# A change to a kernel

A Trainium2 kernel in Tile. Each change is traced through the code before it is run; then its result is given, and at the end why.

## The inputs

From the reference program:

~~~python
D_MODEL = 1024
BATCH = 1
SEQ = 1024
DEPTH = 1
D_CONV = D_MODEL // 2
D_POOL = D_MODEL // 2
D_SC = D_MODEL // 2
CONV_A_K = 31
SC_K = 3
POOL_WINDOWS = (2, 4, 8, 16)
N_POOL_GROUPS = len(POOL_WINDOWS)
POOL_GROUP_DIM = D_POOL // N_POOL_GROUPS
POOL_OUT_DIM = D_MODEL // N_POOL_GROUPS
MAX_WINDOW = max(POOL_WINDOWS)
N_BRANCH = 3
PROJ_SPLITS = (D_CONV, 2 * D_CONV, 2 * D_CONV + D_POOL, 2 * D_CONV + D_POOL + D_SC,
               2 * D_CONV + D_POOL + 2 * D_SC, 2 * D_CONV + D_POOL + 3 * D_SC)
D_IN_PROJ = 2 * D_CONV + D_POOL + 3 * D_SC + N_BRANCH * D_MODEL
N_MEM = 256
XATTN_HEADS = 4
XATTN_HEAD_DIM = D_MODEL // XATTN_HEADS
MOE_GROUPS = 4
EXPERTS_PER_GROUP = 4
N_EXPERTS = MOE_GROUPS * EXPERTS_PER_GROUP
EXPERT_TOP_K = 2
D_EXPERT = D_MODEL // 4
EPS = 1e-6
kernel_name = "hybrid_gated_conv_pool_shortconv_hiermoe"
~~~

The reference program's inputs, by name, type and shape:

~~~text
x: float32 [1, 1024, 1024]
mem: float32 [1, 256, 1024]
norm_mix_g: float32 [1, 1024]
w_in: float32 [1, 1024, 6144]
conv_a_w: float32 [1, 31, 512]
conv_a_b: float32 [1, 512]
ln_a_g: float32 [1, 512]
ln_a_b: float32 [1, 512]
w_a_out: float32 [1, 512, 1024]
w_pool_grp: float32 [1, 4, 128, 256]
pool_scale: float32 [1, 1024]
conv_c_w: float32 [1, 3, 512]
w_c_out: float32 [1, 512, 1024]
w_o: float32 [1, 1024, 1024]
norm_x_g: float32 [1, 1024]
norm_mem_g: float32 [1, 1024]
w_xq: float32 [1, 1024, 1024]
w_xkv: float32 [1, 1024, 2048]
w_xo: float32 [1, 1024, 1024]
norm_ffn_g: float32 [1, 1024]
w_rg: float32 [1, 1024, 4]
b_rg: float32 [1, 4]
w_re: float32 [1, 1024, 16]
b_re: float32 [1, 16]
w_e_gate: float32 [1, 16, 1024, 256]
w_e_up: float32 [1, 16, 1024, 256]
w_e_down: float32 [1, 16, 256, 1024]
norm_f_g: float32 [1024]
~~~

## The kernel

This version passes the check below. Parts that the changes do not touch are left out, as marked.

~~~python
from contextlib import ExitStack
import concourse.bass as bass
import concourse.tile as tile
from concourse import mybir
from concourse.bass import ds
from concourse.masks import make_identity
from concourse._compat import with_exitstack
F32 = mybir.dt.float32
F32R = mybir.dt.float32r
BF16 = mybir.dt.bfloat16
I32 = mybir.dt.int32
AF = mybir.ActivationFunctionType
OP = mybir.AluOpType
AX = mybir.AxisListType
PSUM = bass.MemoryType.PSUM
DRAM = bass.MemoryType.DRAM
P = 128
H = P // 2
D = 1024
S = 1024
KD = D // P
NT = S // P
NMEM = 256
NH = 4
NE = 16
TAPS = 31
PADA = TAPS - 1
PADP = 16
EPS = 1e-6
BIG = 1e30
NBLK = S // P
ORDER = [0, 4, 8, 12, 1, 5, 9, 13, 2, 6, 10, 14, 3, 7, 11, 15]
NF = 13
NB_MORE = NF * (NBLK - 2) + (NE - NF) * NBLK
CW = {}
# ... lines 36 to 40 left out
NCOL = _off
class Split:
    def __init__(self, hi, lo):
        self.hi = hi
        self.lo = lo
    def __getitem__(self, i):
        return Split(self.hi[i], self.lo[i])
def mm3(nc, outs, lhs, rhs, first, last):
    for o, r in zip(outs, rhs):
        nc.tensor.matmul(o, lhsT=lhs.hi, rhs=r.hi, start=first, stop=False)
    for o, r in zip(outs, rhs):
        nc.tensor.matmul(o, lhsT=lhs.hi, rhs=r.lo, start=False, stop=False)
    for o, r in zip(outs, rhs):
        nc.tensor.matmul(o, lhsT=lhs.lo, rhs=r.hi, start=False, stop=last)
class Stream:
    def __init__(self, nc, raw_pool, raw_tag, rings, items, queue):
        self.nc = nc
        self.raws_of = lambda i: (raw_pool, raw_tag, 3)
        self.units_of = lambda i: (nc.scalar, nc.vector)
        self.rings = rings
        self.rings_of = lambda i: self.rings[i % len(self.rings)]
        self.items = items
        self.queue = queue
        self.raw = {}
        self.got = {}
        self.n_dma = 0
        self.n_split = 0
    def load_to(self, n):
        n = min(n, len(self.items))
        while self.n_dma < n:
# ... lines 71 to 73 left out
            if isinstance(r, tuple):
                pool, tag, nb = r
                r = pool.tile([P, D], F32, tag=tag, bufs=nb, name=f"raw{i}")
# ... lines 77 to 80 left out
    def split_to(self, n):
# ... lines 82 to 84 left out
        while self.n_split < n:
            i = self.n_split
            pool, th, tl, nb = self.rings_of(i)
            hi = pool.tile([P, D], F32R, tag=th, bufs=nb, name=f"wh{i}")
            lo = pool.tile([P, D], F32R, tag=tl, bufs=nb, name=f"wl{i}")
# ... lines 90 to 106 left out
    def get(self, i):
        self.split_to(i + 1)
        return self.got[i]
@with_exitstack
def kernel_body(ctx: ExitStack, tc: tile.TileContext, x, mem, rows, cols, w_in, w_ac,
# ... lines 112 to 114 left out
    pe, act, dve, pool_e = nc.tensor, nc.scalar, nc.vector, nc.gpsimd
    dram = ctx.enter_context(tc.tile_pool(name="dram", bufs=1, space=DRAM))
    kv_d = dram.tile([4, P, D], F32, name="kv_d")
    x1_d = dram.tile([S, D], F32, name="x1_d")
    t_d = dram.tile([S + P, D], F32, name="t_d")
    x2_d = dram.tile([S + P, D], F32, name="x2_d")
    blk_d = dram.tile([NB_MORE * P + P, 2], I32, name="blk_d")
    row_d = dram.tile([NB_MORE * P, 6], I32, name="row_d")
    const = ctx.enter_context(tc.tile_pool(name="const", bufs=1))
    psums = ctx.enter_context(ExitStack())
    acc = psums.enter_context(tc.tile_pool(name="acc", bufs=3, space=PSUM))
    sm = psums.enter_context(tc.tile_pool(name="sm", bufs=2, space=PSUM))
    small = ctx.enter_context(tc.tile_pool(name="small", bufs=2))
    minus_half = small.tile([P, 2 * NT], F32, tag="mh", bufs=1, name="minus_half")
    def acc_tile(name):
        t = acc.tile([P, D], F32, tag="acc", name=name)
        return t
    def halves(ap):
        return [ap[:, 0:512], ap[:, 512:1024]]
    ident = const.tile([P, P], F32, name="ident")
    colt = const.tile([P, NCOL + 1], F32, name="colt")
    onesm = const.tile([P, P], F32, name="onesm")
    epst = colt[:, NCOL:NCOL + 1]
    ident2 = colt[:, 0:H]
    def col(name, i=0):
        c = CW[name] + i
        return colt[:, c:c + 1]
    def rstd_of(ss, name, n=1, y=None, base=EPS):
        pool = small if y is None else mo
        v = pool.tile([P, NT], F32, tag="v", bufs=2, name=f"v_{name}")[:, :n]
        if y is None:
            y = pool.tile([P, NT], F32, tag="y", bufs=2, name=f"y_{name}")[:, :n]
        pool_e.tensor_scalar(v, ss, 1.0 / D, base, op0=OP.mult, op1=OP.add)
        pool_e.tensor_tensor(y, v, minus_half[:, :n], op=OP.pow)
        return y
    def sumsq(src, junk, name):
        ss = small.tile([P, 1], F32, tag="ss", name=f"ss_{name}")
        act.activation(junk, src, AF.Square, accum_out=ss)
        return ss
    def transposes(src, name, n=8):
        ps = acc_tile(f"tr_{name}")
        for k in range(n):
            pe.transpose(ps[:, k * P:(k + 1) * P], src[:, k * P:(k + 1) * P], ident)
        return ps
    def split_into(dst, src):
        act.copy(dst.hi, src)
        dve.tensor_tensor(dst.lo, src, dst.hi.bitcast(F32), op=OP.subtract)
    def chan_of(j):
        return merged[:, :, j * P:(j + 1) * P]
    def k8(ap):
        return ap.rearrange("p (k c) -> p k c", k=8)
    mix = ExitStack()
    hpool = mix.enter_context(tc.tile_pool(name="hpool", bufs=1, reuse_waits="tile"))
    hT = Split(hpool.tile([P, KD, S], F32R, name="hTh"), hpool.tile([P, KD, S], F32R, name="hTl"))
    wpool = mix.enter_context(tc.tile_pool(name="wpool", bufs=3, reuse_waits="tile"))
    pre = ExitStack()
    pp = pre.enter_context(tc.tile_pool(name="pp", bufs=1, reuse_waits="tile"))
    memT = Split(pp.tile([P, KD, NMEM], F32R, name="memTh"), pp.tile([P, KD, NMEM], F32R, name="memTl"))
    g_mix = pp.tile([P, D], F32, name="g_mix")
    xr = {}
    def load_rows(key, src, queue):
        t = pp.tile([P, D], F32, tag="xr", bufs=5, name=f"xr_{key}")
        xr[key] = t
        queue.dma_start(t, src)
    def x_load(i):
        load_rows(i, x[i * P:(i + 1) * P, :], nc.sync)
# ... lines 181 to 196 left out
    junk = pp.tile([P, D], F32, name="junk")
# ... lines 198 to 200 left out
    def prep_square(key, b, i, n):
        if i == 0:
            sums[b] = small.tile([P, n], F32, tag="ssb", name=f"ssb{b}")
        act.activation(junk, xr[key], AF.Square, accum_out=sums[b][:, i:i + 1])
    def prep_rstd(b, n):
        rstds[b] = rstd_of(sums[b], b, n)
    def prep_scale(key, b, i, g):
        xn = pp.tile([P, D], F32, tag="xn", bufs=2, name=f"xn_{key}")
        dve.scalar_tensor_tensor(xn, xr[key], rstds[b][:, i:i + 1], g, op0=OP.mult, op1=OP.mult)
        xn_of[key] = xn
    def prep_tr(key):
        xn_of[key] = transposes(xn_of[key], key)
    def prep_ev(key, dst):
        split_into(dst, k8(xn_of.pop(key)))
    mps = [acc_tile(f"tr_m{h}") for h in range(2)]
    for i in range(2):
# ... lines 217 to 233 left out
    st.load_to(7)
    nc.sync.dma_start(g_mix, rows[0:1, :].to_broadcast([P, D]))
    prep_rstd("m", 2)
    rbm = pp.tile([P, NMEM], F32, name="rbm")
    diag = pp.tile([P, 2, P], F32, name="diag")
    for i in range(2):
        dve.tensor_scalar(diag[:, i, :], ident, rstds["m"][:, i:i + 1], None, op0=OP.mult)
    def mem_scale():
        ps = sm.tile([P, 512], F32, tag="sm", name="rbm_ps")
        for i in range(2):
            pe.matmul(ps[:, i * P:(i + 1) * P], lhsT=onesm, rhs=diag[:, i, :], start=True, stop=True)
        act.activation(rbm, ps[:, 0:NMEM], AF.Copy, scale=512.0)
    xplan = {}
    def at(step, f):
        xplan.setdefault(step, []).append(f)
    sq_at, rstd_at, sc_at = [0, 0, 1, 1, 4, 5, 6, 7], [1, 7], [3, 4, 5, 6, 9, 10, 11, 12]
    for t in range(NT):
# ... lines 251 to 260 left out
    def xstep():
        for f in xplan.pop(xat[0], []):
            f()
        xat[0] += 1
    mst_items = []
    W_ITEM = {}
    def add_item(key, ap):
        W_ITEM[key] = len(mst_items)
        mst_items.append((ap, None))
    def add_in(ct):
        add_item(("in", ct), w_in[ct])
    T_AV, T_AG, T_U, T_CX, T_CB, T_CC, T_GA, T_GP, T_GC = 0, 4, 8, 12, 16, 20, 24, 32, 40
# ... lines 273 to 293 left out
    def kv_store(c):
        if c in kv_ev:
            nc.sync.dma_start(kv_d[c // 4], kv_ev.pop(c))
    for c in range(16):
# ... lines 298 to 304 left out
        if c == 0:
            for k in range(KD):
                pe.matmul(o, lhsT=w.hi[:, k * P:(k + 1) * P], rhs=memT.hi[:, k, :], start=k == 0, stop=False)
                pe.matmul(o, lhsT=w.hi[:, k * P:(k + 1) * P], rhs=memT.lo[:, k, :], start=False, stop=False)
            for k in range(KD):
                pe.matmul(o, lhsT=w.lo[:, k * P:(k + 1) * P], rhs=memT.hi[:, k, :], start=False, stop=k == KD - 1)
        else:
            for k in range(KD):
# ... lines 313 to 320 left out
        if c % 4 == 3:
            ev = pp.tile([P, D], F32, tag="ev", bufs=2, name=f"kvev{c}")
# ... lines 323 to 330 left out
    mg_pool = ctx.enter_context(tc.tile_pool(name="mg", bufs=1, side="right", reuse_waits="tile"))
    merged = mg_pool.tile([P, NT, D], F32, name="merged")
    apool = ExitStack()
    ap_ = apool.enter_context(tc.tile_pool(name="convp", bufs=1, side="right", reuse_waits="tile"))
    mp = mix.enter_context(tc.tile_pool(name="mp", bufs=1, reuse_waits="tile"))
    def tmp_tile(name, w=D):
        t = mp.tile([P, D + PADP], F32, tag="tmp", bufs=4, name=name)
        return t[:, :w]
# ... lines 339 to 341 left out
    def fill(n):
        for _ in range(n):
            if fillers:
                fillers.pop(0)()
    conv = [ap_.tile([P, S], F32, name=f"conv{i}") for i in range(4)]
    def queue_conv(i, glu):
        def tap0():
            dve.tensor_scalar(conv[i], glu[:, 0:S], col("conv_w", i * TAPS), col("conv_b", i),
                              op0=OP.mult, op1=OP.add)
        fillers.append(tap0)
        for k in range(1, TAPS):
            fillers.append(lambda k=k: dve.scalar_tensor_tensor(
                conv[i], glu[:, k:k + S], col("conv_w", i * TAPS + k), conv[i], op0=OP.mult, op1=OP.add))
    steps = []
    def proj(key, ev, nfill):
        def mm():
# ... lines 358 to 368 left out
            return ps
        steps.append((W_ITEM[key], mm, ev, nfill))
    sig = {}
    def ev_sig(key):
        def f(ps):
            t = tmp_tile(f"sig{key}")
            act.activation(t, ps, AF.Sigmoid)
            sig[key] = t
        return f
    def stage_a(i):
        proj(("in", T_AG + i), ev_sig(("a", i)), 5)
        def ev(ps):
            glu = ap_.tile([P, PADA + S], F32, tag="glu", bufs=2, name=f"glu{i}")
            pool_e.memset(glu[:, 0:PADA], 0.0)
            dve.tensor_tensor(glu[:, PADA:PADA + S], ps, sig.pop(("a", i)), op=OP.mult)
            queue_conv(i, glu)
        proj(("in", T_AV + i), ev, 5)
    def stage_p(g):
        w = 2 << g
        bh = mp.tile([P, S], F32R, tag="bh", bufs=4, name=f"ph{g}")
        bl = mp.tile([P, S], F32R, tag="bl", bufs=4, name=f"pl{g}")
# ... lines 390 to 412 left out
        for q in range(2):
            j = 2 * g + q
            def mm(j=j, q=q):
                wt = mst.get(W_ITEM[("pool", g)])
                ps = acc_tile(f"psp{j}")
                mm3(nc, halves(ps), wt[:, q * P:(q + 1) * P], [pooled[:, 0:512], pooled[:, 512:1024]], True, True)
                return ps
            def ev(ps, j=j):
                dve.scalar_tensor_tensor(chan_of(j), k8(ps), col("pool_s", j), k8(sig.pop(("p", j))),
                                         op0=OP.mult, op1=OP.mult)
            steps.append((W_ITEM[("pool", g)], mm, ev, 0))
    cbr = []
    def stage_c1(i):
        loc = {}
        def ev_x(ps):
            t = tmp_tile(f"cx{i}")
            act.copy(t, ps)
            loc["x"] = t
        def ev_c(ps):
            p = tmp_tile(f"cp{i}", 2 + S)
            pool_e.memset(p[:, 0:2], 0.0)
            dve.tensor_tensor(p[:, 2:2 + S], ps, loc["x"], op=OP.mult)
            c = tmp_tile(f"cc{i}")
            dve.tensor_scalar(c, p[:, 0:S], col("conv_c", 3 * i), None, op0=OP.mult)
            for k in (1, 2):
                dve.scalar_tensor_tensor(c, p[:, k:k + S], col("conv_c", 3 * i + k), c, op0=OP.mult, op1=OP.add)
            loc["c"] = c
        def ev_b(ps):
            c = loc["c"]
            dve.tensor_tensor(c, ps, c, op=OP.mult)
            b = Split(mp.tile([P, S], F32R, tag="bh", bufs=4, name=f"cbh{i}"),
                      mp.tile([P, S], F32R, tag="bl", bufs=4, name=f"cbl{i}"))
            split_into(b, c)
            cbr.append(b)
        proj(("in", T_CX + i), ev_x, 6)
        proj(("in", T_CC + i), ev_c, 3)
        proj(("in", T_CB + i), ev_b, 5)
    def stage_out(br, tg, j, bvec):
        proj(("in", tg + j), ev_sig((br, j)), 4)
        def mm():
            w = mst.get(W_ITEM[("out", br, j // 2)])
            ps = acc_tile(f"pso{br}_{j}")
            for k in range(4):
                c0 = ((j % 2) * 4 + k) * P
                mm3(nc, halves(ps), w[:, c0:c0 + P], [bvec[k][:, 0:512], bvec[k][:, 512:1024]], k == 0, k == 3)
            return ps
        def mm_halves():
            w = mst.get(W_ITEM[("out", br, j // 2)])
            pss = []
            for c0 in (0, 512):
                ps = sm.tile([P, 512], F32, tag="sm", name=f"pso{br}_{j}_{c0}")
                for k in range(4):
                    w0 = ((j % 2) * 4 + k) * P
                    mm3(nc, [ps], w[:, w0:w0 + P], [bvec[k][:, c0:c0 + 512]], k == 0, k == 3)
                pss.append(ps)
            return pss
        def ev_halves(pss):
            s = k8(sig.pop((br, j)))
            for h, ps in enumerate(pss):
                sh = s[:, 4 * h:4 * h + 4, :]
                mg = chan_of(j)[:, 4 * h:4 * h + 4, :]
                dve.tensor_tensor(sh, ps.rearrange("p (t c) -> p t c", t=4), sh, op=OP.mult)
                (pool_e if h else dve).tensor_tensor(mg, mg, sh, op=OP.add)
        if tg == T_GA and j == 7:
            steps.append((W_ITEM[("out", br, j // 2)], mm_halves, ev_halves, 0))
            return
        def ev(ps):
            s = sig.pop((br, j))
            dve.tensor_tensor(s, ps, s, op=OP.mult)
            dve.tensor_tensor(chan_of(j), chan_of(j), k8(s), op=OP.add)
        steps.append((W_ITEM[("out", br, j // 2)], mm, ev, 1))
    sbr = []
    def ln_queue():
        loc = {}
        def sum4(dst, srcs):
            dve.tensor_tensor(dst, srcs[0], srcs[1], op=OP.add)
            return [lambda s=s: dve.tensor_tensor(dst, dst, s, op=OP.add) for s in srcs[2:]]
        def f_sum():
            loc["t"] = tmp_tile("lnsum")
            dve.tensor_tensor(loc["t"], conv[0], conv[1], op=OP.add)
        def f_add(i):
            dve.tensor_tensor(loc["t"], loc["t"], conv[i], op=OP.add)
        def f_red(h, name):
            ps = sm.tile([P, 512], F32, tag="sm", name=f"{name}{h}")
            pe.matmul(ps, lhsT=onesm, rhs=loc["t"][:, h * 512:(h + 1) * 512], start=True, stop=True)
            loc[name, h] = ps
        def f_cen(i, h):
            sl = conv[i][:, h * 512:(h + 1) * 512]
            dve.tensor_tensor(sl, sl, loc["mean", h], op=OP.subtract)
        def f_sq(i):
            q = tmp_tile(f"lnsq{i}")
            act.activation(q, conv[i], AF.Square)
            if i == 0:
                loc["t"] = q
            else:
                dve.tensor_tensor(loc["t"], loc["t"], q, op=OP.add)
        def f_rstd(h):
            var = loc["var", h]
            if h == 0:
                loc["y"] = tmp_tile("lny")
            y = loc["y"][:, h * 512:(h + 1) * 512]
            act.activation(y, var, AF.Sqrt, bias=epst)
            dve.reciprocal(y, y)
        def f_newton(h):
            var = loc["var", h]
            if h == 0:
                loc["q"] = tmp_tile("lnq")
            y = loc["y"][:, h * 512:(h + 1) * 512]
            q = loc["q"][:, h * 512:(h + 1) * 512]
            for _ in range(2):
                dve.scalar_tensor_tensor(q, var, EPS, y, op0=OP.add, op1=OP.mult)
                dve.tensor_tensor(q, q, y, op=OP.mult)
                dve.tensor_scalar(q, q, -0.5, 1.5, op0=OP.mult, op1=OP.add)
                dve.tensor_tensor(y, y, q, op=OP.mult)
        def f_z(i):
            dve.tensor_tensor(conv[i], conv[i], loc["y"], op=OP.mult)
        def f_silu():
            for i in range(4):
                act.activation(conv[i], conv[i], AF.Silu, scale=col("ln_g", i), bias=col("ln_b", i))
        fillers.append(f_sum)
        fillers.append(lambda: f_add(2))
        fillers.append(lambda: f_add(3))
        for h in range(2):
            fillers.append(lambda h=h: f_red(h, "mean"))
        for i in range(4):
            for h in range(2):
                fillers.append(lambda i=i, h=h: f_cen(i, h))
        for i in range(4):
            fillers.append(lambda i=i: f_sq(i))
        for h in range(2):
            fillers.append(lambda h=h: f_red(h, "var"))
        fillers.append(lambda: (f_rstd(0), f_rstd(1)))
        for h in range(2):
            fillers.append(lambda h=h: f_newton(h))
        for i in range(4):
            fillers.append(lambda i=i: f_z(i))
        fillers.append(f_silu)
    for g in range(4):
        stage_a(g)
# ... lines 552 to 561 left out
    def split_s():
        fill(len(fillers))
        for i in range(4):
            b = Split(mp.tile([P, S], F32R, tag="bh", bufs=4, name=f"sh{i}"),
                      mp.tile([P, S], F32R, tag="bl", bufs=4, name=f"sl{i}"))
            split_into(b, conv[i])
            sbr.append(b)
    a_items = [(w_o[k], None) for k in range(KD)] + [(kv_d[k], None) for k in range(2)] \
        + [(w_q[k], None) for k in range(KD)] + [(kv_d[2 + k], None) for k in range(2)] \
        + [(w_xo[k], None) for k in range(KD)] + [(w_e[e, q], None) for e in range(NE) for q in range(6)]
    for n, (wi, mm, ev, nf) in enumerate(steps):
# ... lines 573 to 575 left out
        if n == s_at:
            split_s()
            apool.close()
            w0p = ctx.enter_context(tc.tile_pool(name="w0p", bufs=1, side="right", reuse_waits="tile"))
# ... lines 580 to 582 left out
        if n == 2:
            for dst in (t_d, x2_d, out):
                nc.sync.dma_start(dst[S:S + P, :], zeros)
        ahead = max(s[0] for s in steps[:n + 3])
        mst.load_to(ahead + 2)
# ... lines 588 to 592 left out
    rp = ctx.enter_context(tc.tile_pool(name="rp", bufs=1, reuse_waits="tile"))
    att = ExitStack()
    xpool = att.enter_context(tc.tile_pool(name="xpool", bufs=1, reuse_waits="tile"))
    sml = att.enter_context(tc.tile_pool(name="sml", bufs=2, reuse_waits="tile"))
    atp = att.enter_context(tc.tile_pool(name="atp", bufs=1, reuse_waits="tile"))
    pool_e.memset(atp.tile([P, 64], F32, name="shift"), 0.0)
    ringp = ctx.enter_context(tc.tile_pool(name="ringp", bufs=1, side="right", reuse_waits="tile"))
    NB = 9
    ring_a = (w0p, "wh3", "wl3", 3)
    ring_b = (ringp, "wh9", "wl9", NB)
    I_KT, I_WQ, I_VT, I_XO, EW = 8, 10, 18, 20, 28
    def rings_of(i):
        if i < EW:
            return ring_a if i < 3 else ring_b
        return ring_b if (i - EW) % 10 < NB else (w0p, "wl3", "wl3", 3)
    ast.rings_of = rings_of
    N_RAW3 = 7
    def raws_of(i):
        n = i - EW
        if n < 8:
            return ringp, "raw2", 4
        if n < 11:
            return merged[:, n - 8, :]
        return raw_of_ring(i)
    def raw_of_ring(i):
        q = (i - EW - 11) % (7 + N_RAW3)
        if q < 3:
            return w0p, "wh3", 3
        return (ringp, "raw2", 4) if q < 7 else (mo, "raw3", N_RAW3)
    ast.raws_of = raws_of
    def units_of(i):
        if i in (EW + 4, EW + 5, EW + 7):
            return act, pool_e
        return act, dve
    ast.units_of = units_of
    def ring_tile(i, name):
        pool, th, tl, nb = ring_a if i < 3 else ring_b
        return Split(pool.tile([P, D], F32R, tag=th, bufs=nb, name=f"{name}h{i}"),
                     pool.tile([P, D], F32R, tag=tl, bufs=nb, name=f"{name}l{i}"))
    grow = xpool.tile([P, D], F32, name="grow")
    w_rt = xpool.tile([P, KD, 20], F32, name="w_rt")
    b_rt = xpool.tile([P, 20], F32, name="b_rt")
    iota256 = xpool.tile([P, 256], F32, name="iota256")
    desc = xpool.tile([P, NE], F32, name="desc")
    trif = xpool.tile([P, P], F32, name="trif")
    tri = xpool.tile([P, P], BF16, name="tri")
    tokp = rp.tile([P, 2, NT], F32, name="tokp")
    tokr = rp.tile([P, 2, NT, 3], F32, name="tokr")
    ones = rp.tile([P, P], BF16, name="ones")
    oneh = xpool.tile([P, 2, NT, 2 * P], BF16, name="oneh")
    w12 = rp.tile([P, 2, NT], F32, name="w12")
    lg = rp.tile([P, NT, 20], F32, name="lg")
    s1 = rp.tile([P, NT, NE], F32, name="s1")
    s2 = rp.tile([P, NT, NE], F32, name="s2")
    gs = rp.tile([P, NT, 4], F32, name="gs")
    gm = rp.tile([P, NT], F32, name="gm")
    m1 = rp.tile([P, NT], F32, name="m1")
    m2 = rp.tile([P, NT], F32, name="m2")
    r12 = rp.tile([P, 2, NT], F32, name="r12")
    msum = rp.tile([P, NE], BF16, name="msum")
    idxf = rp.tile([P, 2, NE], F32, name="idxf")
    toki = rp.tile([P, 2, NE], I32, name="toki")
    wslot = rp.tile([P, 2, NE], F32, name="wslot")
    cnti = rp.tile([P, NE + 4], I32, name="cnti")
    cntf = rp.tile([P, NE + 4], F32, name="cntf")
    res = {}
    def res_load(g, src):
        t = atp.tile([P, D], F32, tag="res", bufs=3, name=f"res{g}")
        nc.sync.dma_start(t, src[(g % NT) * P:(g % NT + 1) * P, :])
        res[g] = t
    def routing_loads():
        nc.sync.dma_start(grow, rows[1:2, :].to_broadcast([P, D]))
        nc.sync.dma_start(w_rt, w_r)
        nc.sync.dma_start(b_rt, b_r.to_broadcast([P, 20]))
        small_int = dict(allow_small_or_imprecise_dtypes=True)
        pool_e.iota(iota256, pattern=[[1, 256]], base=0, channel_multiplier=0, **small_int)
        pool_e.iota(desc, pattern=[[-1, NE]], base=NE, channel_multiplier=0, **small_int)
        pool_e.iota(tokp[:, 0, :], pattern=[[0, NT]], base=0, channel_multiplier=1, **small_int)
        pool_e.iota(tokp[:, 1, :], pattern=[[P, NT]], base=0, channel_multiplier=0, **small_int)
        pool_e.iota(idxf, pattern=[[0, 2], [0, NE]], base=S, channel_multiplier=1, **small_int)
        for k in range(2):
            pool_e.iota(tokr[:, k, :, 1:3], pattern=[[P, NT], [P, 2]], base=-S, channel_multiplier=0, **small_int)
        pool_e.iota(trif, pattern=[[1, P]], base=0, channel_multiplier=-1, **small_int)
    def routing_consts():
        for k in range(KD):
            dve.tensor_scalar(w_rt[:, k, :], w_rt[:, k, :], col("gf", k), None, op0=OP.mult)
        dve.tensor_scalar(tri, trif, 0.0, None, op0=OP.is_gt)
        dve.tensor_tensor(ident2, ident[:, 0:H], ident[:, H:P], op=OP.add)
        dve.memset(ones, 1.0)
        dve.memset(msum, 0.0)
    def row_tile(name):
        t = atp.tile([P, D], F32, tag="xn", bufs=3, name=name)
        return t
    def act_split(name):
        return Split(atp.tile([P, KD, P], F32R, tag="ah", bufs=2, name=f"ah{name}"),
                     atp.tile([P, KD, P], F32R, tag="al", bufs=2, name=f"al{name}"))
    def slot(t):
        return k8(merged[:, t, :])
    live = {}
    def post_norm(ps, g, dst, key):
        r = res[g]
        dve.tensor_tensor(r, ps, r, op=OP.add)
        t = g % NT
        nc.sync.dma_start(dst[t * P:(t + 1) * P, :], r)
        xn = row_tile(f"xn{key}{t}")
        return r, xn, sumsq(r, xn, f"{key}{t}")
    def w_norm(t):
        x1, xn, ss = live.pop(("x1", t))
        dve.tensor_scalar(xn, x1, rstd_of(ss, f"w{t}"), None, op0=OP.mult)
        live["w", t] = xn
    def post_w(ps, t):
        live["x1", t] = post_norm(ps, t, x1_d, "w")
    def tr_back(key, t):
        ps = transposes(live.pop((key, t)), f"{key}{t}")
        act.copy(slot(t), k8(ps))
    def post_s(ps, t):
        sc = 1.0 / 16.0
        mx = sml.tile([P, NH], F32, tag="mx", name=f"mx{t}")
        sums = sml.tile([P, NH], F32, tag="sums", name=f"sums{t}")
        pr = row_tile(f"pr{t}")
        dve.tensor_reduce(mx, ps.rearrange("p (h m) -> p h m", h=NH), axis=AX.X, op=OP.max)
        dve.tensor_scalar(mx, mx, -sc, None, op0=OP.mult)
        for h in range(NH):
            sl = slice(h * NMEM, (h + 1) * NMEM)
            act.activation(pr[:, sl], ps[:, sl], AF.Exp, scale=sc, bias=mx[:, h:h + 1],
                           accum_out=sums[:, h:h + 1])
        live["e", t] = pr, sums
    def s_norm(t):
        pr, sums = live.pop(("e", t))
        dve.reciprocal(sums, sums)
        for h in range(NH):
            sl = slice(h * NMEM, (h + 1) * NMEM)
            dve.tensor_scalar(pr[:, sl], pr[:, sl], sums[:, h:h + 1], None, op0=OP.mult)
        live["s", t] = pr
    def post_v(ps, t):
        x2, xn, ss = post_norm(ps, 16 + t, x2_d, "v")
        r = rstd_of(ss, f"v{t}")
        live["v", t] = r
        live["x2", t] = x2, xn, r
    def v_norm(t):
        x2, xn, r = live.pop(("x2", t))
        dve.scalar_tensor_tensor(xn, x2, r, grow, op0=OP.mult, op1=OP.mult)
        nc.sync.dma_start(t_d[t * P:(t + 1) * P, :], xn)
    def first_max(vals, n, sel, mx, name):
        q = sml.tile([P, NE], F32, tag="fm", name=f"fm_{name}")
        qm = sml.tile([P, 1], F32, tag="fmm", name=f"fmm_{name}")
        dve.tensor_reduce(mx, vals, axis=AX.X, op=OP.max)
        dve.scalar_tensor_tensor(q[:, :n], vals, mx, desc[:, :n], op0=OP.is_equal, op1=OP.mult)
        dve.tensor_reduce(qm, q[:, :n], axis=AX.X, op=OP.max)
        dve.tensor_scalar(sel, q[:, :n], qm, None, op0=OP.is_equal)
    def v_tr(t):
        ps = transposes(res[16 + t], f"v{t}")
        tT = row_tile(f"tT{t}")
        act.copy(tT, ps)
        live["vt", t] = tT
    def logits(pr, tT, ks):
        for k in ks:
            pe.matmul(pr[:, 0:20], lhsT=tT[:, k * P:(k + 1) * P], rhs=w_rt[:, k, :], start=k == 0, stop=k == KD - 1)
    def v_logits(t):
        pr = sm.tile([P, 512], F32, tag="sm", name=f"rt{t}")
        logits(pr, live.pop(("vt", t)), range(KD))
        v_choice(t, pr)
    def v_choice(t, pr):
        dve.scalar_tensor_tensor(lg[:, t, :], pr[:, 0:20], live.pop(("v", t)), b_rt, op0=OP.mult, op1=OP.add)
        gsel = sml.tile([P, 4], F32, tag="gsel", name=f"gsel{t}")
        first_max(lg[:, t, 0:4], 4, gs[:, t, :], gm[:, t:t + 1], f"g{t}")
        dve.tensor_scalar(gsel, gs[:, t, :], -1.0, BIG, op0=OP.add, op1=OP.mult)
        ml = sml.tile([P, 4, 4], F32, tag="ml", name=f"ml{t}")
# ... lines 761 to 766 left out
        both = sml.tile([P, NE], BF16, tag="both", name=f"both{t}")
        dve.tensor_tensor(both, s1[:, t, :], s2[:, t, :], op=OP.add)
        live["both", t] = both
    def v_rank(t):
        both = live.pop(("both", t))
        prk = sm.tile([P, 512], F32, tag="sm", name=f"rk{t}")
        pe.matmul(prk[:, 0:NE], lhsT=ones, rhs=msum, start=True, stop=False)
        pe.matmul(prk[:, 0:NE], lhsT=tri, rhs=both, start=False, stop=True)
        dve.tensor_tensor(msum, msum, both, op=OP.add)
        junk = sml.tile([P, NE], F32, tag="junk", name=f"junk{t}")
# ... lines 777 to 784 left out
        for k, s in ((0, s1), (1, s2)):
            si.append(sml.tile([P, 3, NE], BF16, tag=f"si{k}", name=f"si{k}_{t}"))
# ... lines 787 to 789 left out
    def v_slots(t):
        si = live.pop(("tok", t))
        pi = sm.tile([P, 512], F32, tag="sm", name=f"pi{t}")
        for b in range(2):
            for k in range(2):
                for c in (0, 1 + b):
                    pe.matmul(pi[:, b * NE:(b + 1) * NE], lhsT=oneh[:, k, t, b * P:(b + 1) * P], rhs=si[k][:, c, :],
                              start=k == 0 and c == 0, stop=k == 1 and c > 0)
        flat = idxf.rearrange("p b e -> p (b e)")
        dst = toki.rearrange("p b e -> p (b e)") if t == NT - 1 else flat
        dve.tensor_tensor(dst, flat, pi[:, 0:2 * NE], op=OP.add)
    def act_split_of(t, parts=1):
        a = act_split(f"t{t}")
        n = KD // parts
        for i in range(parts):
            split_into(a[:, i * n:(i + 1) * n, :], slot(t)[:, i * n:(i + 1) * n, :])
        return a
    state = {"a": None}
    def gemm(name, t, w, mid):
        a = state["a"]
        ps = acc_tile(f"{name}{t}")
        if t + 1 < NT:
            state["a"] = act_split_of(t + 1)
        for k in range(KD):
            mm3(nc, halves(ps), a[:, k, :], halves(w[k]), k == 0, k == KD - 1)
            for f in mid.get((t, k), []):
                f()
        return ps
# ... lines 818 to 835 left out
    for i in range(KD):
# ... lines 837 to 847 left out
        act.activation(a.hi, ps, AF.Copy, scale=col("gx", i))
        dve.scalar_tensor_tensor(a.lo, ps, col("gx", i), a.hi.bitcast(F32), op0=OP.mult, op1=OP.subtract)
        wa.append(a)
        if i == 5:
            w_norm(7)
# ... lines 853 to 873 left out
    for j in range(KD):
# ... lines 875 to 888 left out
        split_into(b, ps)
        wv.append(b)
        if j == 1:
            s_norm(7)
# ... lines 893 to 896 left out
    for t in range(T7):
        for key, f in (((t + 1, 1), v_tr), ((t + 1, 3), v_logits), ((t + 1, 6), v_norm), ((t + 2, 0), v_rank), ((t + 2, 5), v_slots)):
            mid.setdefault(key, []).append(lambda t=t, f=f: f(t))
    for t in range(T7):
        ps = gemm("v", t, wv, mid)
# ... lines 902 to 913 left out
    ss = small.tile([P, 1], F32, tag="ss", name="ss_v7a")
    ss2 = small.tile([P, 1], F32, tag="ss", name="ss_v7b")
    ph = [acc_tile(f"v7_{h}")[:, 0:512] for h in range(2)]
    seven = {}
    def cols(h):
        return slice(h * 512, (h + 1) * 512)
    def add_half(h):
        dve.tensor_tensor(x2[:, cols(h)], ph[h], x2[:, cols(h)], op=OP.add)
        act.activation(xn[:, cols(h)], x2[:, cols(h)], AF.Square, accum_out=(ss, ss2)[h])
        (dve if h else pool_e).tensor_tensor(xgr[:, cols(h)], x2[:, cols(h)], grow[:, cols(h)], op=OP.mult)
    def tr_half(h):
        if not h:
            seven["tr"] = acc_tile("tr_v7")
        for k in range(4 * h, 4 * h + 4):
            pe.transpose(seven["tr"][:, k * P:(k + 1) * P], x2[:, k * P:(k + 1) * P], ident)
        act.copy(tT7[:, cols(h)], seven["tr"][:, cols(h)])
# ... lines 930 to 941 left out
    rt7 = sm.tile([P, 512], F32, tag="sm", name="rt7")
# ... lines 943 to 945 left out
    act.activation(xn, xgr, AF.Copy, scale=rstd7)
# ... lines 947 to 952 left out
    ET = mybir.EngineType
    CALC = [ET.PE, ET.Activation, ET.DVE]
    CALC_P = CALC + [ET.Pool]
    pc = sm.tile([P, 512], F32, tag="sm", name="pc")
    pe.matmul(pc[:, 0:NE], lhsT=ones, rhs=msum, start=True, stop=True)
    SLOTS = {"y": (0, 1, 2)}
    mslots = {"y": 0}
    x_free, x_slot = [3, 4, 5, 6, 7], {}
    def mslot(kind):
        i = SLOTS[kind][mslots[kind] % len(SLOTS[kind])]
        mslots[kind] += 1
        return merged[:, i, :]
    xg = {}
    def tok_of_slot(e, b):
        return toki[:, b, ORDER[e]:ORDER[e] + 1]
    def w_of_slot(e, b):
        return wslot[:, b, ORDER[e]:ORDER[e] + 1]
    wtwice = gs.rearrange("p t g -> p (t g)")[:, 0:NE]
    def w_twice(e):
        return wtwice[:, ORDER[e]:ORDER[e] + 1]
    def count_of(e, engines):
        return nc.values_load(cnti[0:1, ORDER[e]:ORDER[e] + 1], engines=engines, min_val=0, max_val=S)
    def by_rows(e, b, move, n=None):
        idx = tok_of_slot(e, b)
        if b == 0 or n:
            n = n or P
            move(n, idx[0:n])
            return
        with tc.If(count_of(e, [ET.Pool]) > P + H) as cmp:
            move(P, idx)
        with cmp.Else():
            move(H, idx[0:H])
    def gather_rows(dst, src, e, b, n=None):
        by_rows(e, b, n=n, move=lambda n, idx: pool_e.indirect_dma_start(
            out=dst[0:n], out_offset=None, in_=src[:, :], in_offset=bass.IndirectOffsetOnAxis(ap=idx, axis=0)))
    def add_rows(ys, idx):
        pool_e.indirect_dma_start(out=x2_d[:, :], out_offset=bass.IndirectOffsetOnAxis(ap=idx, axis=0),
                                  in_=ys, in_offset=None, compute_op=OP.add)
    def gather(e, b):
        x_slot[e, b] = x_free.pop(0)
        xg[e, b] = merged[:, x_slot[e, b], :]
        gather_rows(xg[e, b], t_d, e, b)
    def gathered_used(e, b):
        x_free.append(x_slot[e, b])
    gather(0, 0)
    dve.tensor_copy(cntf[:, 0:NE], pc[:, 0:NE])
    dve.tensor_reduce(cntf[:, NE:NE + 1], cntf[:, 0:NE], axis=AX.X, op=OP.max)
    dve.memset(cntf[:, NE + 1:], 0.0)
    dve.tensor_copy(cnti, cntf)
    def gather_second(e):
        with tc.If(count_of(e, [ET.Pool]) > P):
            gather(e, 1)
# ... lines 1005 to 1007 left out
    def x_tr(src, ps):
        for k in range(KD):
            pe.transpose(ps[k // 4][:, k % 4 * P:(k % 4 + 1) * P], src[:, k * P:(k + 1) * P], ident)
    def x_split(ps, dst):
        for h in range(2):
            split_into(dst[h], ps[h].rearrange("p (k c) -> p k c", k=4))
    def x_in(src, ps, dst):
        x_tr(src, ps)
        x_split(ps, dst)
    def gate_up(xs, w, ps):
        for h in range(2):
            for x, y in (("hi", "hi"), ("hi", "lo"), ("lo", "hi")):
                for k in range(4):
                    c0 = (k % 2) * 512
                    pe.matmul(ps, lhsT=getattr(xs[h], x)[:, k, :], rhs=getattr(w[2 * h + k // 2], y)[:, c0:c0 + 512],
                              start=(h, k, x, y) == (0, 0, "hi", "hi"), stop=(h, k, x) == (1, 3, "lo"))
        return ps
    wfull = xpool.tile([P, 2, NT, NE], F32, name="wfull")
    wpart = xpool.tile([P, 2, NT, 3, NE], BF16, name="wpart")
    gv = xpool.tile([P, NT], F32, name="gv")
    e4 = xpool.tile([P, NT, 4], F32, name="e4")
# ... lines 1029 to 1032 left out
    act.activation(cntf[:, NE + 1:NE + 2], cntf[:, NE + 1:NE + 2], AF.Silu)
    dve.tensor_reduce(gv, e4, axis=AX.X, op=OP.add)
    dve.tensor_scalar(m1, m2, 1.0, None, op0=OP.add)
    dve.tensor_tensor(gv, gv, m1, op=OP.mult)
# ... lines 1037 to 1048 left out
    warm = sm.tile([P, 512], F32, tag="sm", name="warm")
# ... lines 1050 to 1053 left out
    pw = sm.tile([P, 512], F32, tag="sm", name="pw")
# ... lines 1055 to 1073 left out
    mo = ctx.enter_context(tc.tile_pool(name="mo", bufs=1, reuse_waits="tile"))
    def xs_tile(name):
        return [Split(mo.tile([P, 4, P], F32R, tag=f"xh{h}", bufs=2, name=f"xh{h}_{name}"),
                      mo.tile([P, 4, P], F32R, tag=f"xl{h}", bufs=2, name=f"xl{h}_{name}")) for h in range(2)]
    def act_of(ps, name):
        sg = mo.tile([P, 256], F32, tag="sg", bufs=2, name=f"sg{name}")
        act.activation(sg, ps[:, 0:256], AF.Silu)
        dve.tensor_tensor(sg, sg, ps[:, 256:512], op=OP.mult)
        return sg
    def gate_up_out(e, ps):
        if e == 0:
            gather(2, 0)
            gather_second(2)
            return act_of(ps, f"{e}")
        ast.split_to(EW + 6 * e + 8)
        ast.load_to(EW + 6 * e + 23)
        return act_of(ps, f"{e}")
    def next_in(e, ps):
        xs = xs_tile(f"{e + 1}")
        x_in(xg[e + 1, 0], ps, xs)
        gathered_used(e + 1, 0)
        if e + 3 <= NE - 1:
            gather(e + 3, 0)
        return xs
# ... lines 1098 to 1100 left out
    xs0 = next_in(0, [sm.tile([P, 512], F32, tag="sm", name=f"xe1_{h}") for h in range(2)])
    psums.close()
    bank = ctx.enter_context(tc.tile_pool(name="bank", bufs=1, space=PSUM))
    def bank_tile(name, tag="bank"):
        t = bank.tile([P, 512], F32, tag=tag, bufs={"bank": 5, "at": 1, "y": 2}[tag], name=name)
        return t
    def bank_pair(name, tag="bank"):
        return [bank_tile(f"{name}_{h}", tag) for h in range(2)]
    at_all = bank_tile("at", "at")
    def act_tiles(name):
        return (at_all,
                Split(mo.tile([P, 2 * P], F32R, tag="aTh", bufs=3, name=f"aTh{name}"),
                      mo.tile([P, 2 * P], F32R, tag="aTl", bufs=3, name=f"aTl{name}")))
    def act_tr(sg, ps, aT):
        for f in range(2):
            pe.transpose(ps[:, f * P:(f + 1) * P], sg[:, f * P:(f + 1) * P], ident)
        split_into(aT, ps[:, 0:2 * P])
    def down(ps, aT, w, h, fs=(0, 1)):
        for f in fs:
            mm3(nc, [ps[h]], aT[:, f * P:(f + 1) * P],
                [w[4 + f][:, h * 512:(h + 1) * 512]], f == 0, f == 1)
    def x_split_half(ps, dst):
        for h in range(2):
            src = ps[h].rearrange("p (k c) -> p k c", k=4)[:, :, 0:H]
            xh = dst[h].hi
            act.copy(xh[:, :, 0:H], src)
            dve.tensor_tensor(xh[:, :, H:P], src, xh[:, :, 0:H].bitcast(F32), op=OP.subtract)
    def gate_up_half(xs, w, ps):
        for h in range(2):
            for y in ("hi", "lo"):
                for k in range(4):
                    c0 = (k % 2) * 512
                    pe.matmul(ps, lhsT=xs[h].hi[:, k, :], rhs=getattr(w[2 * h + k // 2], y)[:, c0:c0 + 512],
                              start=(h, k, y) == (0, 0, "hi"), stop=(h, k, y) == (1, 3, "lo"))
        return ps
    def act_half(ps, e, buf):
        act.copy(buf[:, 0:256], ps[:, 0:256])
        dve.tensor_scalar(buf[:, 256:512], ps[:, 256:512], w_twice(e), None, op0=OP.mult)
    def act_tr_half(buf, ps, aT):
        for f in range(4):
            pe.matmul(ps[:, f * H:(f + 1) * H], lhsT=buf[:, f * P:(f + 1) * P], rhs=ident2, start=True, stop=True)
        s, a = buf[:, 512:640], buf[:, 640:768]
        act.activation(s, ps[:, 0:P], AF.Silu)
        dve.tensor_tensor(a, s, ps[:, P:2 * P], op=OP.mult)
        ah = aT.hi.rearrange("p (f c) -> p f c", f=2)
        a = a.rearrange("p (f c) -> p f c", f=2)
        act.copy(ah[:, :, 0:H], a)
        dve.tensor_tensor(ah[:, :, H:P], a, ah[:, :, 0:H].bitcast(F32), op=OP.subtract)
    def down_half(ps, aT, w):
        for h in range(2):
            for f in range(2):
                for y in ("hi", "lo"):
                    pe.matmul(ps[h], lhsT=aT.hi[:, f * P:(f + 1) * P], rhs=getattr(w[4 + f], y)[:, h * 512:(h + 1) * 512],
                              start=(f, y) == (0, "hi"), stop=(f, y) == (1, "lo"))
    def put_half(ps, e, buf):
        last_ones = e >= NF
        ys = fin[e, 1] if last_ones else mslot("y")
        for h in range(2):
            c = slice(h * 512, (h + 1) * 512)
            yh = ys[0:H, c]
            act.copy(buf[0:H, c], ps[h][H:P, :])
            if last_ones:
                dve.tensor_tensor(yh, ps[h][0:H, :], yh, op=OP.add)
                dve.tensor_tensor(yh, buf[0:H, c], yh, op=OP.add)
            else:
                dve.tensor_tensor(yh, ps[h][0:H, :], buf[0:H, c], op=OP.add)
        if not last_ones:
            by_rows(e, 1, lambda n, idx: add_rows(ys[0:n], idx), n=H)
    def y_out(ps, e, b):
        ys = mslot("y")
        for h in range(2):
            yh = ys[:, h * 512:(h + 1) * 512]
            if h == 1:
                dve.tensor_scalar(yh, ps[h], w_of_slot(e, b), None, op0=OP.mult)
            else:
                act.activation(yh, ps[h], AF.Copy, scale=w_of_slot(e, b))
        by_rows(e, b, lambda n, idx: add_rows(ys[0:n], idx), n=P)
    grow2 = mo.tile([P, D], F32, name="grow2")
    fjunk = mo.tile([P, D], BF16, name="fjunk")
    pa, aT = act_tiles("0")
    nsum = mo.tile([P, NT], F32, name="nsum")
    nrstd = mo.tile([P, NT], F32, name="nrstd")
    fsum = mo.tile([P, NE - NF, 2, 2], F32, name="fsum")
    frstd = mo.tile([P, NE - NF, 2], F32, name="frstd")
    N_ITEMS = EW + 6 * NE
    nat, fin, staged = {}, {}, {}
    def norm_load(t):
        pool, tag, nb = raw_of_ring(N_ITEMS + t)
        nat[t] = pool.tile([P, D], F32, tag=tag, bufs=nb, name=f"nat{t}")
        nc.sync.dma_start(nat[t], x2_d[t * P:(t + 1) * P, :])
    def norm_squares(*ts):
        for t in ts:
            act.activation(fjunk, nat[t], AF.Square, accum_out=nsum[:, t:t + 1])
    def norm_rstd(t0, t1):
        rstd_of(nsum[:, t0:t1], f"n{t0}", t1 - t0, nrstd[:, t0:t1])
    def norm_scale(*ts):
        for t in ts:
            r = nrstd[:, t:t + 1]
            dve.scalar_tensor_tensor(nat[t], nat[t], r, grow2, op0=OP.mult, op1=OP.mult)
            nc.sync.dma_start(out[t * P:(t + 1) * P, :], nat[t])
    def f_home(e, b):
        if (e, b) in ((NF, 0), (NF, 1), (NF + 1, 0)):
            return 2 * (e - NF) + b
        return x_slot[{(NF + 1, 1): (NF, 1), (NE - 1, 0): (NE - 1, 0), (NE - 1, 1): (NF + 1, 1)}[e, b]]
    def rows_in(e, b, n=None):
        t = merged[:, f_home(e, b), :]
        gather_rows(t, x2_d, e, b, n)
        fin[e, b] = t
    def rows_out(dst, e, b, n=None):
        by_rows(e, b, n=n, move=lambda n, idx: pool_e.indirect_dma_start(
            out=dst[:, :], out_offset=bass.IndirectOffsetOnAxis(ap=idx, axis=0), in_=fin[e, b][0:n], in_offset=None))
    def final_add(ps, e, b):
        for h in range(2):
            f = fin[e, b][:, h * 512:(h + 1) * 512]
            dve.scalar_tensor_tensor(f, ps[h], w_of_slot(e, b), f, op0=OP.mult, op1=OP.add)
    def y_keep(ps, e):
        staged[e] = merged[:, x_slot[NF + 1, 0], :]
        act.activation(staged[e][:, 0:512], ps[0], AF.Copy, scale=w_of_slot(e, 0))
        dve.tensor_scalar(staged[e][:, 512:1024], ps[1], w_of_slot(e, 0), None, op0=OP.mult)
    def kept_add(e):
        dve.tensor_tensor(fin[e, 0], fin[e, 0], staged[e], op=OP.add)
    def final_squares(e, b):
        for h in range(2):
            f = fin[e, b][:, h * 512:(h + 1) * 512]
            act.activation(fjunk[:, 0:512], f, AF.Square, accum_out=fsum[:, e - NF, b, h:h + 1])
    def final_rstd(e, b):
        ss = fsum[:, e - NF, b]
        pool_e.tensor_scalar(ss[:, 0:1], ss[:, 0:1], 1.0 / D, EPS, op0=OP.mult, op1=OP.add)
        rstd_of(ss[:, 1:2], f"f{e}_{b}", 1, frstd[:, e - NF, b:b + 1], base=ss[:, 0:1])
    def final_scale(e, b):
        f = fin[e, b]
        dve.scalar_tensor_tensor(f, f, frstd[:, e - NF, b:b + 1], grow2, op0=OP.mult, op1=OP.mult)
    def put(ps, e, b, half=None):
        if half is not None:
            put_half(ps, e, half)
# ... lines 1236 to 1246 left out
    def hook(e, place):
        for f in HOOKS.get((e - NE, place), []):
            f()
    def rows_of(e):
        with tc.If(count_of(e, [ET.Pool]) > P):
            rows_out(out, e, 1)
        rows_out(out, e, 0)
    HOOKS = {
# ... lines 1255 to 1347 left out
    for e in range(NE):
# ... lines 1349 to 1355 left out
        if e == NF - 3:
            nc.sync.dma_start(grow2, rows[2:3, :].to_broadcast([P, D]))
        hook(e, "pre")
        yps = bank_pair(f"y{e}", "y") if last else None
# ... lines 1360 to 1363 left out
        with tc.If(n_e > P) as cmp:
            with tc.If(n_e > P + H) as cmp2:
                two_blocks(e, False)
            used = dict(mslots)
            mslots.update(begun)
# ... lines 1369 to 1385 left out
    with tc.If(nc.values_load(cnti[0:1, NE:NE + 1], min_val=0, max_val=S) > 2 * P):
        oxs = xs_tile("o")
        oraw = [merged[:, q, :] for q in range(7)]
        ow = [Split(ringp.tile([P, D], F32R, tag="wh9", bufs=NB, name=f"owh{q}"),
                    ringp.tile([P, D], F32R, tag="wl9", bufs=NB, name=f"owl{q}")) for q in range(6)]
        bt = mo.tile([P, 2], I32, name="bt")
        bw = mo.tile([P, 6], I32, name="bw")
        pos = oraw[4].rearrange("p (i k t) -> p i k t", k=2, t=NT)
        posm, posd, over = pos[:, 0], pos[:, 1], pos[:, 2]
# ... lines 1395 to 1417 left out
        pool_e.iota(posd, pattern=[[0, 2], [0, NT]], base=NB_MORE * P, channel_multiplier=1, **small_int)
# ... lines 1419 to 1425 left out
        dve.tensor_tensor(over, r12, over, op=OP.is_ge)
        dve.tensor_tensor(posm, posm, over, op=OP.mult)
# ... lines 1428 to 1431 left out
        for k in range(2):
            for t in range(NT):
                pool_e.indirect_dma_start(
                    out=blk_d[:, :], out_offset=bass.IndirectOffsetOnAxis(ap=posi[:, k, t:t + 1], axis=0),
                    in_=entry[:, k, t, :], in_offset=None)
        w_rows = w_e.rearrange("e q p d -> (e q p) d")
        with tc.For_i(0, NB_MORE * P, P) as r:
# ... lines 1439 to 1441 left out
            with tc.If(rv < S):
                for q in range(6):
                    pool_e.indirect_dma_start(out=oraw[1 + q], out_offset=None, in_=w_rows[:, :],
                                              in_offset=bass.IndirectOffsetOnAxis(ap=bw[:, q:q + 1], axis=0))
                pool_e.indirect_dma_start(out=oraw[0], out_offset=None, in_=t_d[:, :],
                                          in_offset=bass.IndirectOffsetOnAxis(ap=bt[:, 0:1], axis=0))
                for q in range(6):
                    split_into(ow[q], oraw[1 + q])
# ... lines 1450 to 1464 left out
_ARGS = ["x", "mem", "rows", "cols", "w_in", "w_ac", "w_pool", "w_o", "w_q", "w_kv", "w_xo", "w_r", "b_r", "w_e"]
def _layout(inputs):
    import numpy as np
    v = {n: np.asarray(a) for n, a in inputs.items()}
    def col_tiles(w, k):
        return w.reshape(k, P, w.shape[1] // P, P).transpose(2, 1, 0, 3).reshape(-1, P, k * P)
    def chan(w, n):
        return w.reshape(n, P).T
    def taps(w):
        return w.T.reshape(-1, P, w.shape[0]).transpose(1, 0, 2).reshape(P, -1)
# ... lines 1475 to 1480 left out
    a["mem"] = v["mem"][0]
    a["rows"] = np.stack([v["norm_mix_g"][0], v["norm_ffn_g"][0], v["norm_f_g"]])
    a["cols"] = np.concatenate([
        taps(v["conv_a_w"][0]), chan(v["conv_a_b"][0], 4), chan(v["ln_a_g"][0], 4), chan(v["ln_a_b"][0], 4),
        chan(v["pool_scale"][0], 8), taps(v["conv_c_w"][0]), chan(v["norm_x_g"][0], 8), chan(v["norm_ffn_g"][0], 8),
        chan(v["norm_mem_g"][0], 8), np.broadcast_to(cinv.reshape(1, 64), (P, 64))], axis=1)
    a["w_in"] = col_tiles(v["w_in"][0], KD)
    a["w_ac"] = np.stack([col_tiles(v[n][0], 4).reshape(4, 2, P, 512).transpose(0, 2, 1, 3).reshape(4, P, D)
# ... lines 1489 to 1493 left out
    a["w_xo"] = v["w_xo"][0].reshape(KD, P, D)
    a["w_r"] = np.concatenate([v["w_rg"][0], v["w_re"][0]], axis=1).reshape(KD, P, 20).transpose(1, 0, 2)
    a["b_r"] = np.concatenate([v["b_rg"], v["b_re"]], axis=1)
    gu = np.stack([v["w_e_gate"][0], v["w_e_up"][0]], axis=2).reshape(NE, 4, 2, P, 512)
    gu = gu.transpose(0, 1, 3, 2, 4).reshape(NE, 4, P, D)
    a["w_e"] = np.concatenate([gu, v["w_e_down"][0].reshape(NE, 2, P, D)], axis=1)[ORDER]
    return {n: np.ascontiguousarray(a[n]) for n in _ARGS}
def kernel(**inputs):
    import numpy as np
    import concourse.bacc as bacc
    from concourse.bass_utils import run_bass_kernel_spmd
    nc = bacc.Bacc("TRN2", target_bir_lowering=False, num_devices=1)
    arrays, args = {}, []
    for name, a in _layout(inputs).items():
        arrays[f"in_{name}_dram"] = a
        args.append(nc.dram_tensor(f"in_{name}_dram", a.shape, mybir.dt.from_np(a.dtype), kind="ExternalInput").ap())
    args.append(nc.dram_tensor("out_0_dram", (S + P, D), F32, kind="ExternalOutput").ap())
# ... lines 1511 to 1515 left out
~~~

## The check

Each version is built for the chip and then run in the instruction-level simulator with its race detector on. The run must end, and the outputs must be finite and agree with the reference within bounds. A version can fail by a data race, a semaphore race, a deadlock, NaN or inf, wrong values, a read of memory that it has not written, or a refusal by the build. The simulator fills memory that was never written with NaN and refuses most reads of bytes that still belong to an earlier tile. Tile gives a tile its slot at its first write; tiles of one tag take their slots in the order in which the code first writes them, while other ready work may be reordered; a deadlock over slots is found when the kernel is built.

## Change 1, to the kernel above

~~~diff
--- before.py
+++ after.py
@@ -1181,9 +1181,10 @@
     nsum = mo.tile([P, NT], F32, name="nsum")
     nrstd = mo.tile([P, NT], F32, name="nrstd")
     fsum = mo.tile([P, NE - NF, 2, 2], F32, name="fsum")
+    between = mo.tile([P, 1], F32, name="between")
     frstd = mo.tile([P, NE - NF, 2], F32, name="frstd")
     N_ITEMS = EW + 6 * NE
-    nat, fin, staged = {}, {}, {}
+    nat, fin, staged, scatters = {}, {}, {}, []
     def norm_load(t):
         pool, tag, nb = raw_of_ring(N_ITEMS + t)
         nat[t] = pool.tile([P, D], F32, tag=tag, bufs=nb, name=f"nat{t}")
@@ -1207,8 +1208,14 @@
         gather_rows(t, x2_d, e, b, n)
         fin[e, b] = t
     def rows_out(dst, e, b, n=None):
-        by_rows(e, b, n=n, move=lambda n, idx: pool_e.indirect_dma_start(
-            out=dst[:, :], out_offset=bass.IndirectOffsetOnAxis(ap=idx, axis=0), in_=fin[e, b][0:n], in_offset=None))
+        def move(n, idx):
+            pool_e.memset(between, 0.0)
+            i = pool_e.indirect_dma_start(
+                out=dst[:, :], out_offset=bass.IndirectOffsetOnAxis(ap=idx, axis=0), in_=fin[e, b][0:n], in_offset=None)
+            for j in scatters:
+                tc.declare_no_dep(i.ins, j.ins, reason="different rows")
+            scatters.append(i)
+        by_rows(e, b, n=n, move=move)
     def final_add(ps, e, b):
         for h in range(2):
             f = fin[e, b][:, h * 512:(h + 1) * 512]
~~~

### Trace

1. The hunks in order.
 - Hunk 1a adds `between = mo.tile([P, 1], F32, name="between")`. It is one new tag in pool `mo`, bufs=1, 4 bytes of data per partition.
 - Hunk 1b adds the Python list `scatters`, shared by every later call of `rows_out`.
 - Hunk 2 replaces the lambda in `rows_out` by `move(n, idx)`. It is a Pool memset of `between`, the same indirect scatter into `dst`, a `tc.declare_no_dep(i.ins, j.ins, ...)` against every earlier scatter, and an append. It touches DRAM `out` through index tile `toki`, SBUF `fin[e, b]` and `between`.

2. `between`: space and legality. The tile takes one padded slot of some tens of bytes, so the growth is small. The total of `mo` with the left pools cannot be formed from the print. `pool_e.memset(between, 0.0)` is a GpSimd write of fp32 in SBUF, and no PSUM is involved. Nothing reads `between`, so no unwritten read comes from it. Its first write may be inside a `tc.If`, but the tag has a single tile that is never requested again, so no later tile waits on its slot.

3. Does the memset order one scatter after another? The memset writes `between`; the scatter reads `fin[e, b]` and `toki` and writes `dst`. No byte is shared. The memset of trip 2 has a write-after-write only with the memset of trip 1, on the same engine. Pool therefore does memset, issue scatter 1, memset, issue scatter 2. The Trainium skill states that two DMAs through one engine or queue are not ordered: a later one may finish while an earlier one's write is still pending, and only the completion semaphore gives the order. The memset waits on no such semaphore, so it separates issue only.

4. What the old code had: each scatter names `out=dst[:, :]`, the whole of `out`, so Tile drew a write-after-write edge from each scatter to the next and Pool waited for the earlier completion. After the change the pair loop over `scatters` drops exactly those edges, for every pair. Edges with the `norm_scale` stores into `out[t * P:(t + 1) * P, :]` are not named in the declaration. The edge of a scatter on its own `fin[e, b]` also remains.

5. Is the stated reason, "different rows", true for real tokens? `rows_of(e)` calls `rows_out(out, e, 1)` under `count > P`, then `rows_out(out, e, 0)`. `fsum` is shaped for `NE - NF` = 3 experts, e = 13, 14, 15, and `ORDER` gives 7, 11, 15 there. These are the fourth experts of groups 1, 2 and 3. `gsel` masks all groups but the chosen one (`first_max(lg[:, t, 0:4], 4, gs...)`), so a token's experts belong to one group. A token thus has at most one of 7, 11, 15, and within one expert each token has one slot. For real tokens the rows are indeed different.

6. Is it true for empty slots? `pool_e.iota(idxf, pattern=[[0, 2], [0, NE]], base=S, channel_multiplier=1, ...)` starts every slot (p, b, e) at S + p. `dve.tensor_tensor(dst, flat, pi[:, 0:2 * NE], op=OP.add)` adds token contributions; `tokr` carries terms based at `-S`, which take the start off for a filled slot. An empty slot gets zero added and keeps S + p, for every e and b alike. `out` has `(S + P, D)` rows, so S + p is in bounds, and these writes really happen: rows 1024 to 1151.

7. Which padding rows does each scatter write? With count c for an expert:
 - Block 0 always moves n = 128. If c < 128, partitions c..127 write rows 1024+c..1151.
 - Block 1 runs when c > 128. For c up to 192 the Else branch moves `idx[0:H]`, and partitions c-128..63 write rows 1024+(c-128)..1087. Above 192 it moves all 128, and partitions c-128..127 are padding.
 
 Examples: c = 120 writes rows 1144..1151 and c = 110 writes 1134..1151, so they share 1144..1151. c = 140 writes 1036..1087 and c = 150 writes 1046..1087, so they share 1046..1087.

8. Can three experts avoid sharing? The mean count is 1024 × 2 / 16 = 128. Two experts below 128 always share row 1151. Two in 129..191 always share row 1087. Among three experts, two are on the same side of 128 by counting, unless one sits exactly on a full block or is far above 192. The actual counts are in the inputs, which are not printed, but an overlap is close to unavoidable. Each scatter writes from its own `fin` rows.

9. Does something else order two such scatters? Pool issues them in program order, and a later one waits on DVE's `final_scale` for its own tile. That DVE work reads `fin[e, b]`, `frstd` and `grow2`, none of which an earlier scatter writes. Its slots come from `f_home`, which uses separate homes for the six blocks, so there is no write-after-read on a shared `fin` tile by those lines. `memset(between)` adds nothing, by step 3. The calls in `HOOKS` and in `two_blocks`/`one_block` are left out. Whether a `tc.If` edge or reuse of a DMA lane happens to wait for the first scatter is not shown either, and that is a way out.

10. Does the overlap show as a wrong value? The padding rows lie past S, and early `zeros` stores also go to `dst[S:S + P, :]` for `out`, so they are dump rows. Finite `fin` contents land there, and real rows are not affected. Wrong values or NaN are therefore not the likely first symptom. The overlap is a DRAM write against a DRAM write.

11. `by_rows` with the new `move`: the lambda and the function both take `(n, idx)`. The inner `n` shadows the outer, as in the old lambda, and `fin[e, b][0:n]` keeps its shape. The If and Else branches each append an instruction; a no-dep between exclusive branches is harmless. The remaining reads of `toki` and `fin` are unaltered, and between the scatters edges are only removed, so a deadlock is not likely.

12. Weighing. The removed edges were the only printed order between scatters that write the common padding rows S + p, and also the only order if the detector takes the whole of `out` as written. The forecast is a data race on DRAM `out`. A pass remains possible if conditional blocks or DMA lanes order the scatters anyway, or if the rows of an indirect write are not compared. A refusal over space is a small remainder.

Verdict before the run: it fails with a data race (chance of passing: 32 in 100).

### Result

The version failed with a data race.

~~~text
RaceCondition: Single-core race (core 0)
WRITE(out_0_dram) without proper synchronization with prior op WRITE(out_0_dram) that updates DMASW1_49 to 144, but this WRITE only waited on DMASW1_49 >= 128. Both are SDMA packets (numbered per (queue, engine) ring, over the whole run, in the order their producers registered them): prior is packet #46 on SWDGE queue 0 (qPoolDynamic) engine 9; current is packet #47 on SWDGE queue 0 (qPoolDynamic) engine 9: same ring (engine 9), but no packet from #46 up to (not including) #47 carries DMB or WB, and a bit on the later packet itself orders nothing before it. Remedy: DMB or WB on the earlier pac [cut]
Prior Instruction I-12794 :  PL DMACopy wait:S[DVE_49]>=1069 out=[dt.float32@out_0_dram_set:[[1024, 1152], [1, 1024]]] in=[dt.float32@merged_808_set:[[8192, 128], [1, 1024]], dt.int32@toki_4475_set+7:[[32, 128], [1, 1]], R[Pool_last_index_12792]] queue=qPoolDynamic mode=Copy oob_is_err=True cce_op=AluOpType.bypass single_packet=False ant_dge_precooked=False  update:S[DMASW1_49]+=16
Current Instruction I-12829 :  PL DMACopy wait:S[DVE_49]>=1070 out=[dt.float32@out_0_dram_set:[[1024, 1152], [1, 1024]]] in=[dt.float32@merged_808_set+2048:[[8192, 128], [1, 1024]], dt.int32@toki_4475_set+11:[[32, 128], [1, 1]], R[Pool_last_index_12827]] queue=qPoolDynamic mode=Copy oob_is_err=True cce_op=AluOpType.bypass single_packet=False ant_dge_precooked=False  update:S[DMASW3_49]+=16
~~~

## Trying a fix

Steps 6 to 8 found this: I-12794 (toki+7) and I-12829 (toki+11) are block 0 of experts 13 and 14, sharing padding rows S + p. Only one expert's two blocks are disjoint, since block 1 runs when block 0 is full, so here `declare_no_dep` is limited to them.

~~~diff
--- before.py
+++ after.py
@@ -1213,7 +1213,8 @@
             i = pool_e.indirect_dma_start(
                 out=dst[:, :], out_offset=bass.IndirectOffsetOnAxis(ap=idx, axis=0), in_=fin[e, b][0:n], in_offset=None)
-            for j in scatters:
-                tc.declare_no_dep(i.ins, j.ins, reason="different rows")
-            scatters.append(i)
+            for key, j in scatters:
+                if key == (e, 1 - b):
+                    tc.declare_no_dep(i.ins, j.ins, reason="different rows")
+            scatters.append(((e, b), i))
         by_rows(e, b, n=n, move=move)
     def final_add(ps, e, b):
~~~

Scatters of different experts keep their edges, so the second waits for the first one's completion before rewriting a padding row. Blocks 0 and 1 of one expert stay free of each other and share no row. No space is added. The remaining risk is that an earlier expert's edge was recorded only through the conditional block 1 scatter; dropping that link could leave block 0 unordered against the earlier expert. Chance of passing: 70 in 100.

The patched version passed the check.

The run confirms that restoring order between experts removes the race; the patched version was not run on a chip. The patch cures the fault and gives up overlap between experts. "Only one expert's two blocks are disjoint" is too strong: a full block 0 shares no row with another expert's scatter. That the two reported scatters share rows rests on their counts, which are not printed: the message names the whole of `out` and no row. Whether a kept no-dep pair ran is not shown. `pool_e.memset(between, 0.0)` still orders no scatter.

## Why change 1 failed

A no-dep declaration between two scatters that can both run is sound only where they share no row, empty slots included, or where something else orders them. The stated reason holds for tokens but not for those slots: `idxf` starts at `base=S, channel_multiplier=1`, the same for every expert. Before the change, the write-after-write edge through `out=dst[:, :]` protected them. On a chip the two writes would be unordered too, but only in rows past S, which no printed line reads; the host's use of `out` is left out, so harm there is unlikely (not run).

The trace in hindsight. Steps 6 to 8 decided it, and step 3 showed that the memset separates issue only.

The failing run settles step 9's doubt: neither `tc.If` nor a DMA lane ordered this pair, since the lane wait stopped at 128. The patched version passes with the edges between experts back, which fits steps 4 and 12. It does not settle whether the checker compares single rows, which step 12 left open. Step 5 leaned on left-out lines of `v_choice`, and step 8 on counts that are not printed.

To carry over. When a change declares indirect scatters independent because their rows differ, work out the indices of the unused slots too: a shared padding row makes the writes overlap, so keep an order for every pair that can share one, or give their unused slots separate rows.
